# A change to a kernel

A Trainium2 kernel in raw Bass. Each change is traced through the code before it is run; then its result is given, and at the end why.

## The inputs

From the reference program:

~~~python
D_MODEL = 1024
BATCH = 1
SEQ = 256
DEPTH = 2
EPS = 1e-6
GRID_W = 64
D_MIX = D_MODEL
HEAD_DIM = 64
ATT_HEADS = (D_MIX // 2) // HEAD_DIM
ATT_KV_HEADS = 2
ATT_GROUP = ATT_HEADS // ATT_KV_HEADS
ATT_WIDTH = ATT_HEADS * HEAD_DIM
KV_WIDTH = ATT_KV_HEADS * HEAD_DIM
ATT_SCALE = HEAD_DIM ** -0.5
Q_BLOCK = 128
ROPE_THETA = 10000.0
ROPE_AXIS_DIM = HEAD_DIM // 2
HGRN_WIDTH = D_MIX // 4
HGRN_DK = 64
HGRN_DV = 64
HGRN_HEADS = HGRN_WIDTH // HGRN_DV
HGRN_CHUNK = 16
CONV_WIDTH = D_MIX - ATT_WIDTH - HGRN_WIDTH
CONV_KERNEL = 31
CONV_PAD = (CONV_KERNEL - 1) // 2
D_FF = 4 * D_MODEL
IN_COLS = ATT_WIDTH + 2 * KV_WIDTH + 5 * HGRN_WIDTH + 2 * CONV_WIDTH
N_A_LAYERS = DEPTH // 2
N_B_LAYERS = DEPTH - N_A_LAYERS
DN_ALPHA = (2.0 * DEPTH) ** 0.25
DN_BETA = (8.0 * DEPTH) ** -0.25
LN_EPS = 1e-5
HEAD_NORM_EPS = 1e-6
MIX_WIDTH = D_MODEL
MEM_LEN = 256
MEM_HEADS = 4
MEM_HEAD_DIM = D_MODEL // 16
MEM_WIDTH = MEM_HEADS * MEM_HEAD_DIM
GLA_HEADS = 4
GLA_GATE_RANK = 16
def setup_inputs(seed=0):
    out = dict(first_inputs(seed))
    for name, value in second_inputs(seed + 1).items():
        if name != "x":
            out[name + "_2"] = value
    return out
def setup_inputs(seed=0):
    import zlib
    import numpy as np
    out = dict(_drawn_inputs(seed))
    spreads = {}
    factors = {'q_norm': 5.952,
     'k_norm': 6.797,
     'conv_ln_b': 4.442,
     'a_b_gate_2': 8.0,
     'a_norm_g_2': 21.918}
    for name, (base, spread) in spreads.items():
        noise = np.random.default_rng([zlib.crc32(name.encode()), seed]).standard_normal(out[name].shape)
        drawn = base * np.exp(spread * noise) if base else spread * noise
        out[name] = jnp.asarray(drawn.astype(out[name].dtype))
    for name, factor in factors.items():
        out[name] = (out[name] * factor).astype(out[name].dtype)
    return out
~~~

## The kernel

This version passes the check below. Parts that the changes do not touch are left out, as marked.

~~~python
from contextlib import ExitStack
import numpy as np
import concourse.bass as bass
from concourse import mybir
F32 = mybir.dt.float32
BF16 = mybir.dt.bfloat16
F32R = mybir.dt.float32r
I32 = mybir.dt.int32
U32 = mybir.dt.uint32
ALU = mybir.AluOpType
ACT = mybir.ActivationFunctionType
AX = mybir.AxisListType
P = 128
TOK = 256
TT = TOK // P
D = 1024
KT = D // P
DEPTH = 2
HP = 2048
SLOTS = 4
HEAD = 64
# ... lines 22 to 31 left out
GLA_H, GLA_K, GLA_V, GLA_C = 4, 96, 192, 64
MEM_H = 4
# ... lines 34 to 42 left out
PAIRS = KEYS // 2
# ... lines 44 to 57 left out
N_MEM = 2 * DEPTH
N_IN, N_OUT, N_UP, N_DOWN = 10, 4, 16, 16
N_FIRST = N_IN + N_OUT + N_UP + N_DOWN
N_MIX2, N_WQ, N_DENSE, N_SHARED = [11, 10], 8, 2 * PAIRS, 6
N_SECOND = [m + N_OUT + N_WQ + N_DENSE for m in N_MIX2]
HP_FIRST = [N_MEM + l * N_FIRST for l in range(DEPTH)]
HP_SHARED = N_MEM + DEPTH * N_FIRST + N_SECOND[0]
HP_SECOND = [N_MEM + DEPTH * N_FIRST, HP_SHARED + N_SHARED]
# ... lines 66 to 90 left out
        self.eng, self.own, self.count = eng, own, {}
    def mark(self, ins, s=None, n=1):
        s = self.own if s is None else s
        self.count[s.name] = self.count.get(s.name, 0) + n
        ins.then_inc(s, n)
        return self.count[s.name]
    def step(self, ins, s=None):
        s = self.own if s is None else s
        self.eng.wait_ge(s, self.mark(ins, s))
def build(nc, stream, x_in, mem_in, const_in, par_in, lb_in, par2_in, wg2_in, mask_in, lev_in, rows_in, sk_in, out):
    ctx = ExitStack()
    with ctx:
        sems = {}
        def sem(name):
            if name not in sems:
                sems[name] = ctx.enter_context(nc.semaphore(name))
            return sems[name]
# ... lines 108 to 117 left out
        HI = [at(f"hi{i}", [P, HP], F32R) for i in range(SLOTS)]
        LO = [at(f"lo{i}", [P, HP], F32R) for i in range(SLOTS)]
        XH = at("xh", [P, KT, TOK], F32R)
        XL = at("xl", [P, KT, TOK], F32R)
        cst0 = cursor[0]
        CST = at("cst", [P, N_CONST])
        SMALL = at("small", [P, 112])
# ... lines 125 to 157 left out
        PM = at("pm", [P, 3, 2, TOK], off=r1)
# ... lines 159 to 172 left out
        def flat(t):
            return t.rearrange("p a b -> p (a b)")
# ... lines 175 to 178 left out
        MIX2 = at("mix2", [P, KT, TOK])
        KVL = at("kvl", [P, 1024])
        QM = at("qm", [P, 2, TOK])
        PM2 = at("pm2", [P, 2, 2, TOK])
        PT2 = at("pt2", [P, 2, 2, TOK])
        both = cursor[0]
        GO2 = at("go2", [P, TT, 768], off=both)
        GSQ = at("gsq", [P, GLA_V], off=both + 6144)
# ... lines 187 to 189 left out
        GR = at("gr", [P, TT, 768])
        LG = at("lg", [P, 4, TOK])
        KTD = at("ktd", [P, 4, TOK], off=cursor[0] - 4096)
        GO = at("go", [P, TT, 768], off=cursor[0] - 4096)
        RG = at("rg", [P, TT, 768], off=cursor[0] + 2048)
# ... lines 195 to 200 left out
        STA = at("sta", [P, 4, GLA_V])
# ... lines 202 to 254 left out
        AL = [at(f"al{i}", [P, 512], F32R) for i in range(2)]
        G = [at(f"g{i}", [P, STORES, GB, STORE]) for i in range(2)]
        assert cursor[0] <= end
        cursor[0] = hot0
        OB = [at(f"ob{i}", [P, UNIT, KEYS]) for i in range(HOT)]
        OA = [at(f"oa{i}", [P, UNIT, KEYS]) for i in range(HOT)]
        assert cursor[0] <= end
        tab = [nc.dram_tensor(f"gate_table{l}", [STORES, KEYS, KEYS * STORE], F32).ap() for l in range(DEPTH)]
        x_scr = nc.dram_tensor("x_scratch", [P, TT, D], F32).ap()
# ... lines 264 to 270 stand in the diff
        hi_ready, lo_ready, hp_used = sem("hi_ready"), sem("lo_ready"), sem("hp_used")
        read_out = [True] * N_HP
        for l in range(DEPTH):
            for i in range(N_DOWN - 4):
                read_out[HP_FIRST[l] + N_IN + N_OUT + N_UP + i] = False
            for i in range(N_DENSE):
                read_out[HP_DENSE[l] + i] = False
        def reads_before(i):
            return sum(read_out[j] for j in range(i % 4, i, 4))
        def evicted(eng, i, it=0):
            eng.wait_ge(bank_free[i % 4], reads_before(i) + 1 + it)
        block = ctx.enter_context(nc.Block())
        @block.sync
        def _(sp):
            sp.dma_start(X[:], mem_in.rearrange("(t p) d -> p t d", p=P)).then_inc(sem("mem_loaded"), 16)
            for i in range(SLOTS):
# ... lines 287 to 289 left out
            rounds = N_HP // SLOTS
            with sp.Fori(1, rounds) as g:
                for i in range(SLOTS):
                    sp.wait_ge(lo_ready, g * SLOTS + (i + 1 - SLOTS))
                    sp.dma_start(RAW[:, i, :], stream[g * SLOTS + i]).then_inc(raw_loaded[i], 16)
            for i in range(SLOTS * rounds, N_HP):
                sp.wait_ge(lo_ready, i + 1 - SLOTS)
                sp.dma_start(RAW[:, i % SLOTS, :], stream[i]).then_inc(raw_loaded[i % SLOTS], 16)
# ... lines 298 to 300 left out
        def eight_heads_act(act, a, l, extra, between):
            def exps(n):
# ... lines 303 to 307 left out
                for qt in range(2):
                    ins = act.activation(PM[:, n % 3, qt, :], SB[n % 3][:, 256 * qt:256 * qt + 256], ACT.Exp, scale=HEAD ** -0.5,
                                         bias=SMALL[:, c + 2 + qt:c + 3 + qt], accum_out=SMALL[:, c + 4 + qt:c + 5 + qt])
# ... lines 311 to 317 left out
            for n in range(8):
# ... lines 319 to 328 left out
                between(n)
            out_(7)
            act.wait_ge(sem("o_ready"), 8 * l + 8)
        def attention_act(act, a, g0, heads, scale, dst, part, PM=PM, PT=PT, between=lambda n: None, panel=lambda n: None):
            def tail(n):
# ... lines 334 to 336 left out
                panel(n + 1)
# ... lines 338 to 340 left out
            for n in range(heads):
# ... lines 342 to 346 left out
                for qt in range(2):
                    ins = act.activation(PM[:, g % 2, qt, :], M[g % 2][:, 256 * qt:256 * qt + 256], ACT.Exp,
                                         scale=scale, bias=SMALL[:, c + 2 + qt:c + 3 + qt], accum_out=SMALL[:, c + 4 + qt:c + 5 + qt])
                a.mark(ins, sem("exp_ready"))
                if n == 0:
                    panel(0)
                if n >= 1:
                    tail(n - 1)
                between(n)
# ... lines 356 to 358 left out
        def _(act):
            a = Steps(act, sem("act_step"))
            nxt = [0]
            def hi(i, it=0):
                act.wait_ge(raw_loaded[i % SLOTS], 16 * (i // SLOTS + 1) + it * 16)
                if i >= SLOTS:
                    act.wait_ge(hp_used, i + 1 - SLOTS + it * SLOTS)
                act.activation(HI[i % SLOTS][:], RAW[:, i % SLOTS, :], ACT.Copy).then_inc(hi_ready, 1)
            def hi_to(n):
                while nxt[0] < min(n, N_HP):
                    hi(nxt[0])
                    nxt[0] += 1
# ... lines 371 to 382 left out
            def sigmoid(t, signal):
                a.step(act.activation(t, t, ACT.Ln, bias=1.0))
                a.mark(act.activation(t, t, ACT.Exp, scale=-1.0), signal)
            def rms_rows(junk):
                for tt in range(TT):
                    a.step(act.activation(junk[:, tt, :], X[:, tt, :], ACT.Square, accum_out=SMALL[:, tt:tt + 1]))
                rstd(SMALL[:, 2:4], SMALL[:, 0:2], D, EPS, sem("row_rstd"))
# ... lines 390 to 395 left out
            a.step(act.activation(LBS[:, 0:8], LBS[:, 0:8], ACT.Exp), sem("lb_exp"))
# ... lines 397 to 400 left out
            for l in range(DEPTH):
# ... lines 402 to 404 left out
                for i in (2 * l, 2 * l + 1):
                    act.wait_ge(hp_used, i + 1)
                    act.activation(KVM[:, 512 * (i % 2):512 * (i % 2) + 512], PS[i % 4][:], ACT.Copy).then_inc(bank_free[i % 4], 1)
# ... lines 408 to 411 left out
            for l in range(DEPTH):
# ... lines 413 to 418 left out
                act.wait_ge(hp_used, h0)
# ... lines 420 to 422 left out
                def diags(n0, n1):
                    for n in range(n0, n1):
# ... lines 425 to 427 left out
                        a.mark(act.activation(DG[:, n % DIAGS, :], cst("ident"), ACT.Copy, scale=par(l, "cw", n)), sem("diag_ready"))
                def qk_rstd(j):
                    n = 512 if j < 2 else 256
                    act.wait_ge(sem("qss_done"), 3 * l + j + 1)
                    rstd(flat(QK3[:])[:, 512 * j:512 * j + n], M[2][:, 0:n], HEAD, EPS, sem("qrs_ready"))
                for u in range(N_IN):
                    hi_to(h0 + u + 4)
                    i = h0 + u
                    act.wait_ge(hp_used, i + 1)
# ... lines 437 to 447 left out
                    if u in (2, 3, 8):
                        evicted(act, i)
                        sigmoid(EG[:] if u == 8 else E[:, u - 2, :], sem("gates_ready"))
# ... lines 451 to 462 left out
                sigmoid(SCN[:], sem("scn_ready"))
                diags(taps[3], taps[4])
                act.wait_ge(sem("hss_done"), l + 1)
                rstd(TB[:], M[3][:], HEAD, EPS, sem("hrs_ready"))
# ... lines 467 to 469 left out
                def conv_silu(n):
                    if n == 4:
                        act.wait_ge(sem("cvar_done"), l + 1)
                        rstd(XX[:, 1, 0:256], PS[1][:, 256:512], 256, EPS, sem("crs_ready"))
                    elif n == 5:
                        act.wait_ge(sem("cy_ready"), l + 1)
                        a.step(act.activation(EG[:], AC[:], ACT.Exp, scale=-1.0))
                        sigmoid(EG[:], sem("ceg_ready"))
                    elif n == 6:
                        act.wait_ge(sem("mix_ready"), l + 1)
                        a.mark(act.activation(flat(XH[:, 4:8, :]), flat(MIXF[:, 4:8, :]), ACT.Copy), sem("mixh_ready"))
                eight_heads_act(act, a, l, more_diags, conv_silu)
                a.step(act.activation(flat(XH[:, 0:4, :]), flat(MIXF[:, 0:4, :]), ACT.Copy), sem("mixh_ready"))
                h1 = h0 + N_IN + N_OUT
                hi_to(h1 + 2)
                for u in range(4):
                    evicted(act, h1 - 4 + u)
                rms_rows(XS2)
                hi_to(h1 + 3)
                xh_evict(2 + 2 * l, lambda k: par(l, "norm_mlp", k))
                with act.Fori(0, N_UP // 4) as it:
                    for u in range(4):
                        hi(h1 + u + 3, it)
                        act.wait_ge(hp_used, h1 + u + 1 + it * 4)
                        act.wait_ge(sem("hid_ready"), 16 * l + u + 1 + it * 4)
                        act.activation(RB[:, u % 2, :], PS[(h1 + u) % 4][:], ACT.Relu).then_inc(bank_free[(h1 + u) % 4], 1)
                        evicted(act, h1 + u, it)
# ... lines 497 to 499 left out
                hi_to(h1 + N_UP + N_DOWN + 2)
            for l in range(DEPTH):
                s0 = HP_SECOND[l]
                act.wait_ge(sem("x_ready"), 2 * l + 1)
                act.wait_ge(hp_used, HP_SHARED if l > 0 else s0)
# ... lines 505 to 507 left out
                hi_to(HP_SHARED + 2 if l > 0 else s0 + 3)
                xh_evict(5 + 2 * l)
                if l > 0:
                    for u in range(N_SHARED):
                        hi_to(HP_SHARED + u + 4)
                        i = HP_SHARED + u
                        act.wait_ge(hp_used, i + 1)
                        b = PS[i % 4]
# ... lines 516 to 520 left out
                def mixing_panel(u):
                    hi_to(s0 + u + 4)
                    i = s0 + u
                    act.wait_ge(hp_used, i + 1)
                    b = PS[i % 4]
                    if l == 0 and u >= 5:
                        t, j = (GV, u - 5) if u < 8 else (GR, u - 8)
                        ins = act.activation(t[:, :, 256 * j:256 * j + 256], b[:].rearrange("p (t n) -> p t n", t=2), ACT.Copy)
                    else:
                        t = (QM if u == 4 else GQ[:, 2 * u:2 * u + 2, :] if u < 2 else GK[:, 2 * u - 4:2 * u - 2, :]) if l == 0 \
                            else QM if u == 0 else QD[:, 2 * u - 2:2 * u, :]
                        ins = act.activation(flat(t[:] if t is QM else t), b[:], ACT.Copy)
                    ins.then_inc(bank_free[i % 4], 1)
                k96 = slice(0, GLA_K)
                if l == 0:
                    for u in range(4):
                        mixing_panel(u)
                    act.wait_ge(sem("gpre_read"), 1)
                    act.wait_ge(sem("mix_loaded0"), 64)
                    for h in range(4):
                        ins = act.activation(EXA[k96, h, :], M[h // 2][k96, 256 * (h % 2):256 * (h % 2) + 256], ACT.Abs, bias=P2[k96, h:h + 1])
                    a.step(ins)
                    a.step(act.activation(flat(EXB[k96]), flat(EXA[k96]), ACT.Exp, scale=-1.0))
                    a.step(act.activation(flat(EXA[k96]), flat(EXB[k96]), ACT.Ln, bias=1.0), sem("lsig_ready"))
                    mixing_panel(4)
                    act.wait_ge(sem("cum_ready"), 1)
                    a.mark(act.activation(flat(EXA[k96]), flat(B[k96]), ACT.Exp, scale=1.0 / 16))
                    a.mark(act.activation(flat(EXB[k96]), flat(B[k96]), ACT.Exp, scale=-1.0 / 16))
                    a.mark(act.activation(flat(KE[k96]), flat(KE[k96]), ACT.Exp, scale=1.0 / 16))
                    a.step(act.activation(BL[k96], B[k96].rearrange("p h (n c) -> p (h n) c", c=GLA_C)[:, :, GLA_C - 1], ACT.Exp, scale=1.0 / 16), sem("gexp_ready"))
                    mixing_panel(5)
# ... lines 552 to 583 stand in the diff
                        if kt % 2 == 1:
                            a.mark(ins, sem("mix_high0"))
                else:
                    def slot_out(sl):
                        act.wait_ge(sem("dpt_done"), sl + 1)
                        a.mark(act.activation(flat(PTD[:]), M[2][:], ACT.Copy), sem("dpt_ready"))
                        if p1 + sl < N_MIX2[l]:
                            mixing_panel(p1 + sl)
                        act.wait_ge(sem("dpv_done"), sl + 1)
                        a.mark(act.activation(MIX2[:, sl, :], M[3][:, 0:256], ACT.Copy), sem("do_ready"))
                    for n in range(2 * SLOT_H):
                        act.wait_ge(sem("dnb_ready"), n + 1)
                        c = 48 + 2 * (n % 2)
                        a.mark(act.activation(S3[:, n % 2, :], S3[:, n % 2, :], ACT.Exp, scale=KEYS ** -0.5, bias=SMALL[:, c:c + 1],
                                              accum_out=SMALL[:, c + 1:c + 2]), sem("dexp_ready"))
# ... lines 599 to 601 left out
                    mix_high(0, SLOT_H - 1)
                    mix_high(6, 8)
                    slot_out(SLOT_H - 1)
                    act.wait_ge(sem("do_ready"), SLOT_H)
                    mix_high(SLOT_H - 1, SLOT_H)
                    hi_to(s0 + N_MIX2[l] + 3)
                w0 = s0 + N_MIX2[l] + N_OUT
                hi_to(w0 + 3)
                act.wait_ge(sem("ln_var"), 2 * l + 1)
                rstd(SMALL[:, 60:62], SMALL[:, 56:60].rearrange("p (t k) -> p t k", k=2)[:, :, 1], 1, LN_EPS, sem("ln_rstd"))
# ... lines 612 to 617 left out
                hi_to(w0 + 3)
                xh_evict(6 + 2 * l)
                for u in range(N_WQ):
                    hi_to(w0 + u + 4)
                    i = w0 + u
                    act.wait_ge(hp_used, i + 1)
                    act.activation(flat(QP[:, 2 * u:2 * u + 2, :]), PS[i % 4][:], ACT.Copy).then_inc(bank_free[i % 4], 1)
# ... lines 625 to 629 left out
                def gelu(s):
                    act.wait_ge(hp_used, d0 + u_at(s) + 1)
                    if s >= AHEAD:
                        act.wait_ge(sem("al_ready"), s00 + s - AHEAD + 1)
                    elif s == TABLE_END:
                        for i in range(2):
                            act.wait_ge(sem(f"table_stored{i}"), 16 * (STORES // 2) * (l + 1))
                    act.activation(H[:, s % AHEAD, :], PS[s % 4][:], ACT.Gelu).then_inc(sem("ge_ready"), 1)
                def act_high(s):
                    act.wait_ge(sem("a_ready"), s00 + s + 1)
                    if s >= 2:
                        act.wait_ge(hp_used, d0 + v_at(s - 2) + 1)
# ... lines 642 to 653 left out
                for s in range(AHEAD):
                    hi_to(d0 + s + 4)
                    for c in range(2):
                        for k in units_at(s, KT * c, KT * c + KT):
                            table_copy(k)
                    gelu(s)
                    if 1 <= s < 5:
                        side, tt = divmod(s - 1, 2)
                        act.wait_ge(sem("tf_ready"), l + 1)
                        a.mark(act.activation(TFX[:, side, PH * tt:PH * tt + PH, :, :],
                                              TF[:, tt].rearrange("p (h s) k -> p h s k", s=2)[:, :, side, :].unsqueeze(3).to_broadcast([P, PH, TOPK, TOPK]),
                                              ACT.Copy), sem("tfx_ready"))
                    if s == 6:
                        act.wait_ge(sem("gx_shifted"), l + 1)
                        a.step(act.activation(flat(GX[:]), flat(GX[:]), ACT.Exp), sem("gx_ready"))
# ... lines 669 to 690 left out
                rstd(SMALL[:, 60:62], SMALL[:, 56:60].rearrange("p (t k) -> p t k", k=2)[:, :, 1], 1, LN_EPS, sem("ln_rstd"))
        def eight_heads_dve(dve, v, l, between):
            scale = HEAD ** -0.5
            def head_max(n):
# ... lines 695 to 697 left out
                v.step(dve.tensor_scalar(SMALL[:, c + 2:c + 4], SMALL[:, c:c + 2], -scale, None, ALU.mult), sem("nb_ready"))
# ... lines 699 to 712 left out
        def attention_dve(dve, v, g0, heads, scale, PM=PM, between=lambda n: None):
            def head_max(n):
                g = g0 + n
                c = 16 + 8 * (g % 2)
                dve.wait_ge(sem("sc_done"), g + 1)
                v.step(dve.tensor_reduce(SMALL[:, c:c + 2], M[g % 2][:].rearrange("p (q k) -> p q k", q=2), AX.X, ALU.max))
                v.step(dve.tensor_scalar(SMALL[:, c + 2:c + 4], SMALL[:, c:c + 2], -scale, None, ALU.mult), sem("nb_ready"))
            def head_scale(n):
                g = g0 + n
                c = 16 + 8 * (g % 2)
                dve.wait_ge(sem("exp_ready"), g + 1)
                v.step(dve.reciprocal(SMALL[:, c + 6:c + 8], SMALL[:, c + 4:c + 6]))
                for qt in range(2):
                    ins = dve.tensor_scalar(PM[:, g % 2, qt, :], PM[:, g % 2, qt, :], SMALL[:, c + 6 + qt:c + 7 + qt], None, ALU.mult)
                v.step(ins, sem("sm_ready"))
            head_max(0)
            for n in range(heads):
                if n + 1 < heads:
                    head_max(n + 1)
                head_scale(n)
                between(n)
        @block.vector
        def _(dve):
            v = Steps(dve, sem("dve_step"))
            nxt = [0]
            def lo(i, it=0):
                dve.wait_ge(hi_ready, i + 1 + it * 4)
                dve.tensor_tensor(LO[i % SLOTS][:], RAW[:, i % SLOTS, :], HI[i % SLOTS][:].bitcast(F32), ALU.subtract).then_inc(lo_ready, 1)
            def lo_to(n):
                while nxt[0] < min(n, N_HP):
                    lo(nxt[0])
                    nxt[0] += 1
# ... lines 745 to 760 left out
            def residual(h):
                for u in range(4):
# ... lines 763 to 765 left out
                    dve.wait_ge(hp_used, h + 3 + n)
                    xv = X[:, tt, 512 * n:512 * n + 512]
                    dve.tensor_tensor(xv, xv, PS[(h + u) % 4][:], ALU.add).then_inc(bank_free[(h + u) % 4], 1)
# ... lines 769 to 789 left out
            for l in range(DEPTH):
# ... lines 791 to 796 left out
                for d in range(2):
# ... lines 798 to 803 left out
                    dve.wait_ge(sem("dve_step"), v.count["dve_step"])
# ... lines 805 to 812 left out
                def step(st):
                    dve.wait_ge(sem("hsc_done"), 2 * (STEPS * l + st + 1))
                    if st >= 2:
                        dve.wait_ge(sem("hval_done"), 2 * (STEPS * l + st - 1))
                    for j in range(2):
                        sc, ss = M[j][:], SS[:, st % 2, j, :]
                        if st == 0:
                            ins = dve.tensor_tensor(ss.rearrange("p (h i) -> p h i", i=P), sc.rearrange("p (h i) -> p h i", i=P),
                                                    cst("ident").unsqueeze(1).to_broadcast([P, 4, P]), ALU.mult)
                        elif st <= LEVELS:
                            ins = dve.tensor_tensor(ss.rearrange("p (d h i) -> p d h i", d=2, i=64), sc.rearrange("p (d h i) -> p d h i", d=2, i=64),
                                                    LEV[:, st - 1, :, :].unsqueeze(2).to_broadcast([P, 2, 4, 64]), ALU.mult)
                        else:
                            ins = dve.tensor_copy(ss, sc)
                        v.mark(ins, sem("hsm_ready"))
                    if not 1 <= st <= LEVELS:
                        return
                    n = st - 1
                    m, blocks = 1 << n, 2 * TOK >> st
                    for d in range(2):
                        tot = F[:, d, :] if n == 0 else TOT[(n - 1) % 2][:, d, 0:2 * TOK >> n]
                        tot = tot.rearrange("p (b s) -> p b s", s=2)
                        dve.wait_ge(sem("qs_ready"), 2 * ((LEVELS + 1) * l + n) + d + 1)
                        if st < LEVELS:
                            v.mark(dve.tensor_tensor(TOT[n % 2][:, d, 0:blocks], tot[:, :, 0], tot[:, :, 1], ALU.mult))
                        for t, side in ((KS, d), (QS, 1 - d)):
                            x = halves(t[:, d, :], m)[:, :, side, :]
                            ins = dve.tensor_tensor(x, x, tot[:, :, 1 - side].unsqueeze(2).to_broadcast([P, blocks, m]), ALU.mult)
                        v.mark(ins, sem("qs_ready"))
# ... lines 842 to 865 left out
                for j in range(3):
                    n = 2 if j < 2 else 1
                    dve.wait_ge(sem("rot_done"), 3 * l + j + 1)
                    v.step(dve.tensor_tensor(QK[:, 2 * j:2 * j + n, :], M[2][:, 0:256 * n].rearrange("p (a t) -> p a t", t=TOK),
                                             cst("sin").unsqueeze(1).to_broadcast([P, n, TOK]), ALU.mult), sem("rot_read"))
                dve.wait_ge(sem("dve_step"), v.count["dve_step"])
                v.step(dve.tensor_tensor(flat(QK[:]), flat(QK[:]), flat(QK3[:]), ALU.add), sem("qk_ready"))
                def mix_low(a, b, n):
                    dve.wait_ge(sem("mixh_ready"), n)
                    v.step(dve.tensor_tensor(flat(XL[:, a:b, :]), flat(MIXF[:, a:b, :]), flat(XH[:, a:b, :].bitcast(F32)), ALU.subtract), sem("mixl_ready"))
                def other_outputs(n):
# ... lines 877 to 884 left out
                    elif n == 2:
                        dve.wait_ge(sem("diag_used"), 2 * CONV_K * (l + 1))
                        for ct in range(2):
                            c = slice(256 * ct, 256 * ct + 256)
                            v.step(dve.tensor_scalar(AC[:, c], PS[1][:, c], par(l, "cb", ct), None, ALU.add), sem("cy0_ready"))
# ... lines 890 to 906 left out
                    elif n == 6:
                        dve.wait_ge(sem("ceg_ready"), l + 1)
                        v.step(dve.tensor_tensor(flat(MIXF[:, 6:8, :]), AC[:], EG[:], ALU.mult), sem("mix_ready"))
                    elif n == 7:
                        mix_low(4, 8, 2 * l + 1)
                lo_to(h0 + N_IN + N_OUT)
                eight_heads_dve(dve, v, l, other_outputs)
                mix_low(0, 4, 2 * l + 2)
# ... lines 915 to 918 left out
                lo_to(h1 + 3)
# ... lines 920 to 931 left out
                lo_to(h1 + N_UP + N_DOWN + 2)
                residual(h1 + N_UP + N_DOWN - 4)
            STATS = SMALL[:, 64:112].rearrange("p (t c k) -> p t c k", t=TT, k=6)
            def layer_norm(n, chunks):
                for tt in range(TT):
                    ins = dve.bn_aggr(SMALL[:, 56 + 2 * tt:58 + 2 * tt], STATS[:, tt, 0:chunks, :])
                v.step(ins, sem("ln_var"))
                for tt in range(TT):
                    ins = dve.scalar_tensor_tensor(out=X[:, tt, :], in0=X[:, tt, :], scalar=SMALL[:, 56 + 2 * tt:57 + 2 * tt], in1=ROWS[:, 0, :],
# ... lines 941 to 943 left out
                for tt in range(TT):
                    ins = dve.scalar_tensor_tensor(out=X[:, tt, :], in0=X[:, tt, :], scalar=SMALL[:, 60 + tt:61 + tt], in1=ROWS[:, 1, :],
# ... lines 946 to 961 left out
            k96 = slice(0, GLA_K)
            v.mark(dve.memset(SMALL[:, 43:44], 0.0), sem("x_ready"))
            for l in range(DEPTH):
                s0 = HP_SECOND[l]
                xl_evict(5 + 2 * l)
                lo_to(HP_SHARED + 2 if l > 0 else s0 + 3)
                if l == 0:
                    lo_to(s0 + 7)
# ... lines 970 to 974 left out
                    v.step(dve.tensor_copy(flat(SM[:]).rearrange("p (n c) -> p n c", c=GLA_C), cst("gscan").unsqueeze(1).to_broadcast([P, 16, GLA_C])))
# ... lines 976 to 978 left out
                    bc = B[k96].rearrange("p h (n c) -> p (h n) c", c=GLA_C)
                    v.step(dve.tensor_tensor(KE[k96].rearrange("p h (n c) -> p (h n) c", c=GLA_C),
                                             bc[:, :, GLA_C - 1].unsqueeze(2).to_broadcast([GLA_K, 16, GLA_C]), bc, ALU.subtract), sem("cum_ready"))
                    lo_to(s0 + 8)
                    dve.wait_ge(sem("gexp_ready"), 1)
                    v.mark(dve.tensor_tensor(flat(KE[k96]), flat(KE[k96]), flat(GK[k96]), ALU.mult))
                    v.mark(dve.tensor_tensor(flat(KTD[k96]), flat(EXB[k96]), flat(GK[k96]), ALU.mult))
                    v.step(dve.scalar_tensor_tensor(out=flat(QTD[k96]), in0=flat(GQ[k96]), scalar=GLA_K ** -0.5, in1=flat(EXA[k96]),
# ... lines 987 to 1004 stand in the diff
                            dve.wait_ge(sem("oc_done"), ch + 1)
                        for h in range(4):
                            u_ = UC[ch % 2][h // 2][k96, GLA_V * (h % 2):GLA_V * (h % 2) + GLA_V]
                            if ch == 0:
                                ins = dve.tensor_copy(STA[k96, h, :], u_)
                            else:
# ... lines 1011 to 1023 stand in the diff
                        dve.wait_ge(sem("dsc_done"), n + 1)
                        c = 48 + 2 * (n % 2)
                        for g in range(2):
                            w = slice(0, 512) if g == 0 else slice(512, 768)
                            ins = dve.tensor_tensor(S3[:, n % 2, w], M[g][:, 0:w.stop - w.start], DM[:, n % 2, w], ALU.add)
                        v.step(ins, sem("dsc_read"))
                        v.step(dve.tensor_reduce(SMALL[:, 52:53], S3[:, n % 2, :], AX.X, ALU.max))
                        v.step(dve.tensor_scalar(SMALL[:, c:c + 1], SMALL[:, 52:53], -KEYS ** -0.5, None, ALU.mult), sem("dnb_ready"))
                    def slot_sum(n):
# ... lines 1033 to 1037 left out
                        v.mark(dve.reciprocal(SMALL[:, 53:54], SMALL[:, c:c + 1]))
                        v.step(dve.tensor_tensor(S3[:, n % 2, 0:256], S3[:, n % 2, 0:256], S3[:, n % 2, 256:512], ALU.add))
                        v.step(dve.tensor_tensor(S3[:, n % 2, 0:256], S3[:, n % 2, 0:256], S3[:, n % 2, 512:768], ALU.add))
                        v.step(dve.tensor_scalar(o, S3[:, n % 2, 0:256], SMALL[:, 53:54], None, ALU.mult), sem("dsm_ready"))
                    lo_to(s0 + 9)
                    slot_max(0)
                    for n in range(2 * SLOT_H):
                        if n == 4:
                            lo_to(s0 + N_MIX2[l])
# ... lines 1047 to 1049 left out
                lo_to(s0 + N_MIX2[l] + 3)
                if l == 0:
                    for kt in range(6):
                        if kt % 2 == 0:
                            dve.wait_ge(sem("mix_high0"), kt // 2 + 2)
                        v.mark(dve.scalar_tensor_tensor(out=XL[:, kt, :], in0=M[kt // 2][:, 256 * (kt % 2):256 * (kt % 2) + 256], scalar=P2[:, 4 + kt:5 + kt],
                                                        in1=XH[:, kt, :].bitcast(F32), op0=ALU.mult, op1=ALU.subtract))
                else:
                    mix_low(0, SLOT_H - 1, 1)
                    mix_low(6, 8, 2)
                    mix_low(SLOT_H - 1, SLOT_H, 3)
                dve.wait_ge(sem("dve_step"), v.count["dve_step"])
                v.step(dve.memset(SMALL[:, 46:47], 0.0), sem("mix2l_ready"))
                w0 = s0 + N_MIX2[l] + N_OUT
                lo_to(w0)
                for u in range(4):
                    i = s0 + N_MIX2[l] + u
                    n, tt = divmod(u, 2)
                    if u >= 2:
                        lo_to(w0 + u - 1)
                    dve.wait_ge(hp_used, s0 + N_MIX2[l] + 3 + n)
                    xv = X[:, tt, 512 * n:512 * n + 512]
                    dve.scalar_tensor_tensor(out=xv, in0=xv, scalar=DN_ALPHA, in1=PS[i % 4][:], op0=ALU.mult, op1=ALU.add).then_inc(bank_free[i % 4], 1)
                    evicted(dve, i)
# ... lines 1074 to 1077 left out
                lo_to(w0 + 3)
                d0 = w0 + N_WQ
                if l == 0:
                    v.step(dve.tensor_copy(IOT[:], cst("iota")[:, 0:TOPK].unsqueeze(2).to_broadcast([P, TOPK, TOPK])))
# ... lines 1082 to 1087 left out
                for tt in range(TT):
                    two = TS[:, tt].rearrange("p (h s) k -> p h s k", s=2)
                    for a0, a1, b1, c0 in ((0, FULL, TOPK, 0), (FULL, TOPK, NARROW, FULL * TOPK)):
                        shape = [P, PH, a1 - a0, b1]
                        ins = dve.tensor_tensor(CD[:, tt, :, c0:c0 + (a1 - a0) * b1].rearrange("p h (i j) -> p h i j", j=b1),
                                                two[:, :, 0, a0:a1].unsqueeze(3).to_broadcast(shape),
                                                two[:, :, 1, 0:b1].unsqueeze(2).to_broadcast(shape), ALU.add)
# ... lines 1095 to 1097 left out
                v.step(dve.tensor_tensor(GX[:], BS[:], BS[:, :, 0:1].to_broadcast([P, TT * PH, TOPK]), ALU.subtract), sem("gx_shifted"))
                dve.wait_ge(lo_ready, d0 + POOL_LO)
                nxt[0] = d0 + POOL_LO
                lo_to(d0 + POOL_LO + 1)
# ... lines 1102 to 1127 left out
                v.step(dve.tensor_tensor(SEL[:, 2].rearrange("p t (h k) -> p (t h) k", k=TOPK), GX[:],
                                         GSUM[:].unsqueeze(2).to_broadcast([P, TT * PH, TOPK]), ALU.mult), sem("sel_ready"))
# ... lines 1130 to 1132 left out
                def one_hots(k):
# ... lines 1134 to 1137 left out
                    dve.tensor_tensor(oa[:], cst("iota").unsqueeze(1).to_broadcast([P, UNIT, KEYS]),
                                      PB[:, 0, t:t + UNIT].unsqueeze(2).to_broadcast([P, UNIT, KEYS]), ALU.is_equal).then_inc(sem("oa_ready"), 1)
# ... lines 1140 to 1177 left out
                for tt in range(TT):
                    for n in range(2):
                        xv = X[:, tt, 512 * n:512 * n + 512]
                        ins = dve.scalar_tensor_tensor(out=xv, in0=xv, scalar=DN_ALPHA, in1=M[2 * tt + n][:], op0=ALU.mult, op1=ALU.add)
                        count = v.mark(ins)
                for tt in range(TT):
                    for n in range(2):
                        dve.wait_ge(sem("dve_step"), count - 3 + 2 * tt + n)
# ... lines 1186 to 1188 left out
            v.step(dve.memset(SMALL[:, 45:46], 0.0), sem("x_final"))
        @block.gpsimd
        def _(pool):
            for l in range(DEPTH):
# ... lines 1193 to 1195 left out
                for i in range(w0 + 3, d0 + POOL_LO):
                    pool.wait_ge(hi_ready, i + 1)
                    pool.tensor_tensor(LO[i % SLOTS][:], RAW[:, i % SLOTS, :], HI[i % SLOTS][:].bitcast(F32), ALU.subtract).then_inc(lo_ready, 1)
# ... lines 1199 to 1206 left out
        def _(pe):
            def warm(n, bank):
                for _ in range(n):
                    pe.matmul(bank[:, 0:256], cst("ident"), CST[:, 0:256], start=True, stop=True)
# ... lines 1211 to 1219 left out
            def three(out_, ah, al, bh, bl, first, last, **kw):
                pe.matmul(out_, ah, bh, start=first, stop=False, **kw)
                pe.matmul(out_, ah, bl, start=False, stop=False, **kw)
                return pe.matmul(out_, al, bh, start=False, stop=last, **kw)
            def hp_wait(i, it=0, bank=True):
                pe.wait_ge(lo_ready, i + 1 + it * 4)
                if bank and reads_before(i) > 0:
                    pe.wait_ge(bank_free[i % 4], reads_before(i) + it)
            def half(i, modes, it=0, hh=XH, hl=XL, k0=0, first=True, last=True, between=lambda c: None, inst=None):
                hp_wait(i, it, first)
# ... lines 1230 to 1233 left out
                wh, wl = (t[s][:].rearrange("p (k n) -> p k n", k=KT) for t in (HI, LO))
# ... lines 1235 to 1254 left out
                ins.then_inc(hp_used, 1)
                between(1)
            def wide(i, i0, n, hh, hl, k0, first, last):
                pe.wait_ge(lo_ready, i + 1)
                wh, wl = (t[i % SLOTS][:].rearrange("p (k n) -> p k n", k=KT // 2) for t in (HI, LO))
# ... lines 1260 to 1266 left out
                ins.then_inc(hp_used, 1)
# ... lines 1268 to 1301 left out
            for l in range(DEPTH):
# ... lines 1303 to 1395 left out
                def scores(n):
                    part, g = slice(64 * (n // 4), 64 * (n // 4) + 64), 8 * l + n
# ... lines 1398 to 1415 left out
                for n in range(8):
# ... lines 1417 to 1425 left out
                    elif n == 2:
                        over_channels("cy0_ready", AC, 0, "csum_done")
                    elif n == 3:
# ... lines 1429 to 1432 left out
                    elif n == 1:
# ... lines 1434 to 1438 left out
                for u in range(N_OUT):
                    if u == 2:
                        pe.wait_ge(sem("mixl_ready"), 2 * l + 2)
                    wide(h0 + N_IN + u, h0 + N_IN, u % 2, XH, XL, 4 - 4 * (u // 2), u < 2, u >= 2)
# ... lines 1443 to 1451 left out
            k96 = slice(0, GLA_K)
            for l in range(DEPTH):
                s0 = HP_SECOND[l]
                transposes(5 + 2 * l, X, lambda: pe.wait_ge(sem("x_ready"), 2 * l + 1), 22 if l > 0 else 0, PS[3])
                warm(5, PS[3])
# ... lines 1457 to 1459 left out
                def mixing_panel(u):
                    half(s0 + u, "rr" if l == 0 and u >= 5 else "cc", inst=5 if l == 0 and u == 0 else None)
                if l == 0:
                    for u in range(4):
                        mixing_panel(u)
                    evicted(pe, s0)
                    pe.wait_ge(sem("mix_loaded0"), 64)
                    for h in range(4):
                        ins = pe.matmul(M[h // 2][k96, 256 * (h % 2):256 * (h % 2) + 256], WG2[96:112, GLA_K * h:GLA_K * h + GLA_K],
                                        GQ[96:112, 0, :], start=True, stop=True, tile_position=(96, 0))
                    ins.then_inc(sem("gpre_done"), 1)
                    mixing_panel(4)
                    mixing_panel(5)
                    pe.wait_ge(sem("lsig_ready"), 1)
                else:
                    mixing_panel(0)
# ... lines 1476 to 1490 stand in the diff
                            ins = pe.transpose(M[2 + tt][:, GLA_K * h:GLA_K * h + GLA_K], KE[k96, h, P * tt:P * tt + P], cst("ident")[k96, k96])
                    ins.then_inc(sem("ket_done"), 1)
                    for h in range(4):
                        for ch in range(4):
                            c = slice(GLA_C * ch, GLA_C * ch + GLA_C)
                            a_ = GLA_C * (2 * h + ch // 2)
                            ins = pe.matmul(M[0][64 * (ch % 2):64 * (ch % 2) + 64, a_:a_ + GLA_C], KTD[k96, h, c], QTD[k96, h, c], start=True, stop=True)
                    ins.then_inc(sem("gatt_done"), 1)
                    pe.wait_ge(sem("gattm_ready"), 1)
                    pe.wait_ge(sem("ker_ready"), 1)
                    def chunk_keys_values(ch):
                        r, tt = slice(64 * (ch % 2), 64 * (ch % 2) + 64), ch // 2
                        for h in range(4):
# ... lines 1504 to 1514 stand in the diff
                        for h in range(4):
                            o = M[2 + h // 2][r, GLA_V * (h % 2):GLA_V * (h % 2) + GLA_V]
                            ins = pe.matmul(o, ATT[r, 2 * h + tt, :], GV[r, tt, GLA_V * h:GLA_V * h + GLA_V], start=True, stop=(ch == 0))
# ... lines 1518 to 1527 stand in the diff
                            ins = pe.transpose(M[kt // 2][:, c:c + P], GO2[:, tt, P * kt:P * kt + P], cst("ident"))
                    ins.then_inc(sem("got_done"), 1)
                else:
                    def slot_scores(n):
                        if n >= 1:
                            pe.wait_ge(sem("dsc_read"), n)
                        sl, qt = divmod(n, 2)
                        evicted(pe, s0 + 1 + (GROUPS * sl + GROUPS - 1) // 2)
# ... lines 1536 to 1541 left out
                    for sl in range(SLOT_H):
# ... lines 1543 to 1552 left out
                        if p1 + sl < N_MIX2[l]:
                            mixing_panel(p1 + sl)
# ... lines 1555 to 1562 left out
                warm(7, M[3])
                pe.wait_ge(sem("mix2l_ready"), l + 1)
                for u in range(N_OUT):
                    wide(s0 + N_MIX2[l] + u, s0 + N_MIX2[l], u % 2, XH, XL, 4 * (u // 2), u < 2, u >= 2)
                w0 = s0 + N_MIX2[l] + N_OUT
                transposes(6 + 2 * l, X, lambda: pe.wait_ge(sem("x_ready"), 2 * l + 2), 22)
                def head_scores(h):
                    evicted(pe, w0 + h)
# ... lines 1571 to 1594 left out
                def expert_in(i, b, ready, it=0, between=lambda q: None):
# ... lines 1596 to 1598 left out
                    wh, wl = (t[(d0 + i) % SLOTS][:].rearrange("p (k n) -> p k n", k=KT) for t in (HI, LO))
                    for c in range(2):
                        n = slice(P * c, P * c + P)
                        for k in range(KT):
                            between(KT * c + k)
                            ins = three(b[:, 256 * c:256 * c + 256], wh[:, k, n], wl[:, k, n], XH[:, k, :], XL[:, k, :], k == 0, k == KT - 1)
                    ins.then_inc(hp_used, 1)
                def expert_out(i, s, it=0, per=8):
                    pe.wait_ge(lo_ready, d0 + i + 1 + it * per)
                    pe.wait_ge(sem("al_ready"), s00 + s + 1 + it * 4)
                    vh, vl = (t[(d0 + i) % SLOTS][:].rearrange("p (b n) -> p b n", b=2) for t in (HI, LO))
                    for bi in range(2):
                        for tt in range(TT):
                            for n in range(2):
                                c = slice(512 * n, 512 * n + 512)
                                m = slice(256 * bi + P * tt, 256 * bi + P * tt + P)
                                ins = three(M[2 * tt + n][:], AH[s % 2][:, m], AL[s % 2][:, m], vh[:, bi, c], vl[:, bi, c], False, False, skip_group_check=True)
                    ins.then_inc(hp_used, 1)
# ... lines 1617 to 1765 left out
~~~

## The check

Each version is built for the chip and then run in the instruction-level simulator with its race detector on. The run must end, and the outputs must be finite and agree with the reference within bounds. A version can fail by a data race, a semaphore race, a deadlock, NaN or inf, wrong values, a read of memory that it has not written, or a refusal by the build. The simulator fills memory that was never written with NaN and refuses most reads of bytes that still belong to an earlier tile.

## Change 1, to the kernel above

~~~diff
--- before.py
+++ after.py
@@ -264,7 +264,7 @@
         PS = [ctx.enter_context(nc.psum_tensor(f"lin{i}", [P, 512], F32)) for i in range(4)]
         M = [ctx.enter_context(nc.psum_tensor(f"m{i}", [P, 512], F32)) for i in range(4)]
         SB, TB2, OB2 = [M[0], M[1], PS[0]], [PS[2], PS[3]], [M[2], M[3]]
-        UC = [[M[0], M[1]], [PS[0], PS[1]]]
+        UC = [[M[0], M[1]], [PS[(HP_SECOND[0] + 7) % 4], PS[(HP_SECOND[0] + 8) % 4]]]
         mem_scr = nc.dram_tensor("mem_kv_scratch", [DEPTH, P, 1024], F32).ap()
         raw_loaded = [sem(f"raw_loaded{i}") for i in range(SLOTS)]
         bank_free = [sem(f"bank_free{i}") for i in range(4)]
@@ -552,32 +552,43 @@
                 else:
                     mixing_panel(0)
                 p0 = 6 if l == 0 else 1
+                def mem_panel(n):
+                    if n == 0 or n == 2:
+                        mixing_panel(6 + n // 2)
+                def gate_panel(j):
+                    mixing_panel(8 + j)
+                    evicted(act, s0 + 8 + j)
+                    c = slice(256 * j, 256 * j + 256)
+                    a.step(act.activation(RG[:, :, c], GR[:, :, c], ACT.Exp, scale=-1.0))
+                    a.step(act.activation(RG[:, :, c], RG[:, :, c], ACT.Ln, bias=1.0))
+                    a.mark(act.activation(RG[:, :, c], RG[:, :, c], ACT.Exp, scale=-1.0), sem("rsig_ready"))
                 attention_act(act, a, 16 + 4 * l, MEM_H, HEAD ** -0.5, lambda n: MIX2[64 * (n % 2):64 * (n % 2) + 64, 6 + n // 2, :],
                               lambda n: 64 * (n % 2), PM2, PT2,
-                              panel=lambda n: mixing_panel(p0 + n))
+                              panel=mem_panel if l == 0 else lambda n: mixing_panel(p0 + n))
                 p1 = p0 + MEM_H + 1
                 def mix_high(a0, a1):
                     a.mark(act.activation(flat(XH[:, a0:a1, :]), flat(MIX2[:, a0:a1, :]), ACT.Copy), sem(f"mix_high{l}"))
                 if l == 0:
                     mix_high(6, 8)
-                    hi_to(s0 + N_MIX2[l] + 3)
                     act.wait_ge(sem("ket_done"), 1)
                     for tt in range(TT):
                         ins = act.activation(KER[:, tt, :], M[2 + tt][:, 0:384], ACT.Copy)
                     a.step(ins, sem("ker_ready"))
-                    a.step(act.activation(flat(RG[:]), flat(GR[:]), ACT.Exp, scale=-1.0))
-                    sigmoid(flat(RG[:]), sem("rsig_ready"))
                     for ch in range(4):
                         rows = slice(64 * (ch % 2), 64 * (ch % 2) + 64)
                         act.wait_ge(sem("oc_done"), ch + 1)
                         for j in range(2):
                             ins = act.activation(GO[rows, ch // 2, 384 * j:384 * j + 384], M[2 + j][rows, 0:384], ACT.Copy)
                         a.step(ins, sem("go_ready"))
+                        if ch < 2:
+                            gate_panel(ch)
                         for h in range(4):
                             c = 48 + 4 * (ch // 2) + h
                             ins = act.activation(GSQ[rows, :], GO[rows, ch // 2, GLA_V * h:GLA_V * h + GLA_V], ACT.Square, accum_out=SMALL[rows, c:c + 1])
                             a.step(ins)
                     rstd(SMALL[:, 48:56], SMALL[:, 48:56], GLA_V, EPS, sem("grs_ready"))
+                    gate_panel(2)
+                    hi_to(s0 + N_MIX2[l] + 3)
                     act.wait_ge(sem("got_done"), 1)
                     for kt in range(6):
                         ins = act.activation(XH[:, kt, :], M[kt // 2][:, 256 * (kt % 2):256 * (kt % 2) + 256], ACT.Copy, scale=P2[:, 4 + kt:5 + kt])
@@ -987,18 +998,21 @@
                                                     op0=ALU.mult, op1=ALU.mult), sem("gqk_ready"))
                 p0 = s0 + (6 if l == 0 else 1)
                 lo_to(p0 + 3)
-                attention_dve(dve, v, 16 + 4 * l, MEM_H, HEAD ** -0.5, PM2, between=lambda n: lo_to(p0 + 4 + n))
+                attention_dve(dve, v, 16 + 4 * l, MEM_H, HEAD ** -0.5, PM2, between=lambda n: lo_to(min(p0 + 4 + n, s0 + 12) if l == 0 else p0 + 4 + n))
                 def mix_low(a, b, n):
                     dve.wait_ge(sem(f"mix_high{l}"), n)
                     v.mark(dve.tensor_tensor(flat(XL[:, a:b, :]), flat(MIX2[:, a:b, :]), flat(XH[:, a:b, :].bitcast(F32)), ALU.subtract))
                 if l == 0:
-                    lo_to(s0 + N_MIX2[l])
                     mix_low(6, 8, 1)
                     dve.wait_ge(sem("gatt_done"), 1)
                     cm = cst("causal").unsqueeze(1).to_broadcast([P, 8, GLA_C])
                     v.step(dve.scalar_tensor_tensor(out=ATT[:], in0=cm, scalar=3.0e38, in1=M[0][:].rearrange("p (a c) -> p a c", c=GLA_C),
                                                     op0=ALU.mult, op1=ALU.min))
                     v.step(dve.scalar_tensor_tensor(out=ATT[:], in0=cm, scalar=-3.0e38, in1=ATT[:], op0=ALU.mult, op1=ALU.max), sem("gattm_ready"))
+                    def gate(j):
+                        dve.wait_ge(sem("rsig_ready"), j + 1)
+                        c = slice(256 * j, 256 * j + 256)
+                        v.mark(dve.tensor_tensor(RG[:, :, c], RG[:, :, c], GR[:, :, c], ALU.mult))
                     for ch in range(3):
                         dve.wait_ge(sem("uc_done"), ch + 1)
                         if ch > 0:
@@ -1011,13 +1025,17 @@
                                 ins = dve.scalar_tensor_tensor(out=STA[k96, h, :], in0=STA[k96, h, :], scalar=BL[k96, 4 * h + ch:4 * h + ch + 1],
                                                                in1=u_, op0=ALU.mult, op1=ALU.add)
                         v.step(ins, sem("sta_ready"))
-                    dve.wait_ge(sem("rsig_ready"), 1)
-                    v.step(dve.tensor_tensor(flat(RG[:]), flat(RG[:]), flat(GR[:]), ALU.mult))
+                        if ch > 0:
+                            gate(ch - 1)
                     dve.wait_ge(sem("go_ready"), 4)
-                    v.step(dve.tensor_tensor(flat(GO2[:]), flat(GO[:]), flat(RG[:]), ALU.mult))
                     dve.wait_ge(sem("grs_ready"), 1)
-                    go = GO2[:].rearrange("p t (h c) -> p (t h) c", h=4)
-                    v.step(dve.tensor_tensor(go, go, SMALL[:, 48:56].unsqueeze(2).to_broadcast([P, 8, GLA_V]), ALU.mult), sem("gon_ready"))
+                    v.mark(dve.tensor_tensor(GO2[:].rearrange("p t (h c) -> p (t h) c", h=4), GO[:].rearrange("p t (h c) -> p (t h) c", h=4),
+                                             SMALL[:, 48:56].unsqueeze(2).to_broadcast([P, 8, GLA_V]), ALU.mult))
+                    for c in (slice(0, 512), slice(512, 768)):
+                        if c.start > 0:
+                            gate(2)
+                        dve.wait_ge(sem("dve_step"), v.count["dve_step"])
+                        v.step(dve.tensor_tensor(GO2[:, :, c], GO2[:, :, c], RG[:, :, c], ALU.mult), sem("gon_ready"))
                 else:
                     dve.wait_ge(sem("mix_loaded1"), 48)
                     def slot_max(n):
@@ -1476,15 +1494,30 @@
                     pe.wait_ge(sem("mix_loaded1"), 48)
                 evicted(pe, s0 + (4 if l == 0 else 0))
                 p0 = 6 if l == 0 else 1
+                def row_half(u, tt):
+                    i = s0 + u
+                    if tt == 0:
+                        hp_wait(i)
+                    wh, wl = (t[i % SLOTS][:].rearrange("p (k n) -> p k n", k=KT) for t in (HI, LO))
+                    for k in range(KT):
+                        ins = three(PS[i % 4][:, 256 * tt:256 * tt + 256], XH[:, k, P * tt:P * tt + P], XL[:, k, P * tt:P * tt + P],
+                                    wh[:, k, :], wl[:, k, :], k == 0, k == KT - 1)
+                    if tt == 1:
+                        ins.then_inc(hp_used, 1)
+                def mem_panel(n):
+                    if n == 0:
+                        mixing_panel(6)
+                    elif n < 3:
+                        row_half(7, n - 1)
                 attention_pe(16 + 4 * l, MEM_H, lambda n: QM[64 * (n % 2):64 * (n % 2) + 64, n // 2, :],
                              lambda n: KVL[64 * (n % 2):64 * (n % 2) + 64, 256 * (n // 2):256 * (n // 2) + 256],
                              lambda n, kt: KVL[:, 512 + 256 * kt + 64 * n:512 + 256 * kt + 64 * n + 64], lambda n: 64 * (n % 2), PM2, PT2,
-                             panel=lambda n: mixing_panel(p0 + n))
+                             panel=mem_panel if l == 0 else lambda n: mixing_panel(p0 + n))
                 p1 = p0 + MEM_H + 1
                 pe.wait_ge(sem("o_ready"), 16 + MEM_H * (l + 1))
                 if l == 0:
-                    for u in range(4):
-                        evicted(pe, s0 + N_MIX2[l] - 4 + u)
+                    for u in range(4, 8):
+                        evicted(pe, s0 + u)
                     pe.wait_ge(sem("gqk_ready"), 1)
                     for tt in range(TT):
                         for h in range(4):
@@ -1504,11 +1537,8 @@
                             ins = pe.matmul(UC[ch % 2][h // 2][k96, GLA_V * (h % 2):GLA_V * (h % 2) + GLA_V], KER[r, tt, GLA_K * h:GLA_K * h + GLA_K],
                                             GV[r, tt, GLA_V * h:GLA_V * h + GLA_V], start=True, stop=True)
                         ins.then_inc(sem("uc_done"), 1)
-                    chunk_keys_values(0)
-                    for ch in range(4):
+                    def chunk_out(ch):
                         r, tt = slice(64 * (ch % 2), 64 * (ch % 2) + 64), ch // 2
-                        if ch == 0:
-                            chunk_keys_values(1)
                         if ch >= 1:
                             pe.wait_ge(sem("sta_ready"), ch)
                             pe.wait_ge(sem("go_ready"), ch)
@@ -1518,10 +1548,22 @@
                             if ch > 0:
                                 ins = pe.matmul(o, QTD[k96, h, GLA_C * ch:GLA_C * ch + GLA_C], STA[k96, h, :], start=False, stop=True)
                         ins.then_inc(sem("oc_done"), 1)
-                        if ch == 1:
-                            chunk_keys_values(2)
-                    warm(11, M[0])
-                    pe.wait_ge(sem("gon_ready"), 1)
+                    chunk_keys_values(0)
+                    row_half(8, 0)
+                    chunk_out(0)
+                    row_half(8, 1)
+                    row_half(9, 0)
+                    evicted(pe, s0 + 8)
+                    chunk_keys_values(1)
+                    chunk_out(1)
+                    row_half(9, 1)
+                    chunk_keys_values(2)
+                    chunk_out(2)
+                    row_half(10, 0)
+                    chunk_out(3)
+                    row_half(10, 1)
+                    warm(4, M[0])
+                    pe.wait_ge(sem("gon_ready"), 2)
                     for kt in range(6):
                         for tt in range(TT):
                             c = 256 * (kt % 2) + P * tt
~~~

### Trace

1. Hunks in order.
 - `UC`: the odd pair moves from PS[0], PS[1] to PS[(HP_SECOND[0]+7)%4], PS[(HP_SECOND[0]+8)%4].
 - ACT, l=0: the attention callback becomes `mem_panel`, which takes panels 6 and 7 only. Panels 8 to 10 move to `gate_panel(j)` (GR, RG, `rsig_ready`), and `hi_to(s0 + N_MIX2[l] + 3)` moves late.
 - DVE: the `between` of the attention is capped at s0+12, and `lo_to(s0 + N_MIX2[l])` is removed.
 - DVE gating: `gate(j)` works by 256-column slices, and `gon_ready` is raised twice.
 - PE attention: `row_half` and `mem_panel`, with waits on panels 4 to 7.
 - PE chunks: panels 8 to 10 are interleaved with `chunk_out` and `chunk_keys_values`, and PE then waits for `gon_ready` 2.

2. Constants. N_IN+N_OUT+N_UP+N_DOWN = 46 and N_MEM = 4, so HP_SECOND[0] = 4+92 = 96 = s0. Panel u has bank u%4: 6→2, 7→3, 8→0, 9→1, 10→2. The new odd UC pair is PS[3], PS[0], the banks of panels 7 and 8.

3. Is UC[1] overwritten while a panel is unread? PE waits `evicted` for panels 4 to 7 before the chunks, which covers PS[3]. `evicted(pe, s0 + 8)` stands right before `chunk_keys_values(1)`, which covers PS[0]. Panel 9 uses PS[1] and panel 10 uses PS[2], neither of them in UC. The banks are disjoint; this closes.

4. Does `chunk_keys_values(2)` overwrite M[0], M[1] too soon? It follows `chunk_out(1)`, which waits `sta_ready` 1, and DVE raises that after reading UC[0] for ch=0. The earlier attention scores in M[0] are covered by `gattm_ready`. This closes.

5. Order of `hp_used`. PE ends panel 6 at panel(0), panel 7 at panel(2) (the `tt == 1` half), and panels 8, 9, 10 in the chunk section. The Trainium skill states that matmuls complete in program order, so the counts s0+7 to s0+11 arrive in panel order. ACT reads panel 7 at its own panel(2), the same index. Closed.

6. Supply of high parts from ACT. `mixing_panel(u)` first calls `hi_to(s0 + u + 4)`, which creates HI for indices up to s0+u+3.
 - Before the attention, `mixing_panel(5)`: `hi_to(s0+9)`, last index s0+8.
 - panel(0): `mixing_panel(6)`, `hi_to(s0+10)`, last index s0+9.
 - panel(1): nothing.
 - panel(2): `mixing_panel(6 + 2 // 2)` = 7, `hi_to(s0+11)`, last index s0+10, so `hi_ready` = s0+11 = 107.
 - panel(3), panel(4): nothing.
 The next call is `gate_panel(0)`: `mixing_panel(8)`, `hi_to(s0+12)`, the first to make index s0+11. It sits in the chunk loop after `act.wait_ge(sem("oc_done"), ch + 1)` with ch=0.

7. Demand for high parts on DVE. `lo(i)` waits `hi_ready` ≥ i+1. With p0 = s0+6 in the DVE block, `between=lambda n: lo_to(min(p0 + 4 + n, s0 + 12))` gives:
 - n=0: `lo_to(s0+10)`, last index s0+9, needs 106: supplied at ACT panel(0).
 - n=1: `lo_to(s0+11)`, last index s0+10, needs 107: supplied at ACT panel(2).
 - n=2: `lo_to(s0+12)`, last index s0+11, needs `hi_ready` ≥ 108.
 - n=3: min(s0+13, s0+12) = s0+12, nothing new.
 The old pairing was exact: ACT panel(2) was `mixing_panel(8)` with `hi_to(s0+12)`. Now ACT panel(2) stops at s0+11 while DVE still asks for s0+12.

8. Could n=1 itself be stuck? It needs ACT panel(2), which runs in `tail(1)`, called in the head loop at n=2. `attention_dve` issues `head_max(2)` and `head_scale(1)` before between(1), so DVE has raised `nb_ready` for head 2 and `sm_ready` for head 1 by then. The visible needs of ACT up to there are met. The inside of `tail` and of `attention_pe` is left out; between(2) fails whether or not this one passes.

9. Could something else raise `hi_ready` to 108? `hi` is the printed producer, called through `hi_to` and in the `Fori` of the first layers. `attention_act` is defined outside the scalar block, where `hi_to` is not in scope, so its left-out lines can reach it only through `panel` or `between`; `between` keeps its empty default. Might `nxt` be ahead already? `hi(s0+11)` waits `hp_used` ≥ s0+8, which is met only when PE has finished panel 7, so it cannot have run before the attention. GpSimd only makes LO, from w0+3 on. No other source is printed.

10. Following the cycle. DVE stops in between(2), after `head_scale(2)` and `head_max(3)`. `head_scale(3)` is behind it on the same queue, so the fourth `sm_ready` of this attention is never raised. Beyond that, `gattm_ready` is raised by DVE only after `attention_dve` returns. PE has `pe.wait_ge(sem("gattm_ready"), 1)` before `chunk_keys_values(0)` and `chunk_out(0)`, and `oc_done` 1 comes from `chunk_out(0)`. ACT needs `oc_done` 1 before `gate_panel(0)` makes HI index s0+11. So DVE waits for ACT, ACT for PE, PE for DVE. Even if ACT and PE finish the attention, this loop stands.

11. Could the removed `hi_to(s0 + N_MIX2[l] + 3)` have broken it? It stood after `mix_high(6, 8)` and before `ket_done`; it now stands after `gate_panel(2)`, deeper behind `oc_done`. No printed ACT line between panel(2) and `gate_panel(0)` makes another HI.

12. Remaining places, briefly. `gate(0)` follows `sta_ready` for ch=1 and waits `rsig_ready` 1, which ACT raises after go_ready 1. `gon_ready` is counted twice and waited at 2. The GO2 products are ordered by a `dve_step` wait. GR and RG slices match panel by panel. No fault was met here.

13. Weighing. The loop of step 10 is on every schedule, because each engine's queue runs in order and the count 108 has no reachable producer. It is reached before any new UC or gating access. The forecast is a hang in the first memory attention of the second stage.

Verdict before the run: it deadlocks (chance of passing: 4 in 100).

### Result

The version deadlocked.

~~~text
DeadlockException: Deadlock detected!
simulate(): machine quiescent with 14 timeline(s) still parked — deadlock:
  Core 0: PE waits for DVE, DVE waits for ACT, ACT waits for PE.
  The program has branches, so an instruction said to be still to come may never run.
  Core 0: PE is stuck at I-12360 (EventSemaphore, just before kernel.py:1304): sm_ready (Sem204) is 19 and must be >= 20. DVE I-4823 (TensorScalarPtr, kernel.py:737) would add 1, but comes 3 instructions after I-4818, where DVE is stuck; 4 more instructions would add t
~~~

## Trying a fix

Steps 7 and 10 found it: the cap `s0 + 12` parks DVE, so `sm_ready` stays 19, short of 20; the message is cut there. The repair caps at `s0 + 11`. Behind it, `mix_high(6, 8)` and `mix_low(6, 8, 1)` overwrite `XH`, `XL` before panels 8–10 read them: both move.

~~~diff
--- before.py
+++ after.py
@@ -570,5 +570,4 @@
                     a.mark(act.activation(flat(XH[:, a0:a1, :]), flat(MIX2[:, a0:a1, :]), ACT.Copy), sem(f"mix_high{l}"))
                 if l == 0:
-                    mix_high(6, 8)
                     act.wait_ge(sem("ket_done"), 1)
                     for tt in range(TT):
@@ -589,4 +588,5 @@
                     rstd(SMALL[:, 48:56], SMALL[:, 48:56], GLA_V, EPS, sem("grs_ready"))
                     gate_panel(2)
+                    mix_high(6, 8)
                     hi_to(s0 + N_MIX2[l] + 3)
                     act.wait_ge(sem("got_done"), 1)
@@ -999,10 +999,9 @@
                 p0 = s0 + (6 if l == 0 else 1)
                 lo_to(p0 + 3)
-                attention_dve(dve, v, 16 + 4 * l, MEM_H, HEAD ** -0.5, PM2, between=lambda n: lo_to(min(p0 + 4 + n, s0 + 12) if l == 0 else p0 + 4 + n))
+                attention_dve(dve, v, 16 + 4 * l, MEM_H, HEAD ** -0.5, PM2, between=lambda n: lo_to(min(p0 + 4 + n, s0 + 11) if l == 0 else p0 + 4 + n))
                 def mix_low(a, b, n):
                     dve.wait_ge(sem(f"mix_high{l}"), n)
                     v.mark(dve.tensor_tensor(flat(XL[:, a:b, :]), flat(MIX2[:, a:b, :]), flat(XH[:, a:b, :].bitcast(F32)), ALU.subtract))
                 if l == 0:
-                    mix_low(6, 8, 1)
                     dve.wait_ge(sem("gatt_done"), 1)
                     cm = cst("causal").unsqueeze(1).to_broadcast([P, 8, GLA_C])
@@ -1037,4 +1036,5 @@
                         dve.wait_ge(sem("dve_step"), v.count["dve_step"])
                         v.step(dve.tensor_tensor(GO2[:, :, c], GO2[:, :, c], RG[:, :, c], ALU.mult), sem("gon_ready"))
+                    mix_low(6, 8, 1)
                 else:
                     dve.wait_ge(sem("mix_loaded1"), 48)
~~~

ACT supplies `hi_ready` 107 at panel(2), which `lo_to(s0 + 11)` needs, and that covers panel 10. Index s0+11 waits for the later `lo_to(s0 + N_MIX2[l] + 3)`. `gate_panel(2)` waits for panel 10 on `hp_used`, so `XH` and `XL` are free when overwritten; `mix_high0` still counts that copy first. The risk left is in hidden overlays or in the left-out attention lines, and it looks small. Chance of passing: 86 in 100.

The patched version passed the check.

The run confirms that both edits together end the hang and give right values; the patched version was not run on a chip. It cures the fault and keeps the split panels. No run tested the `mix_high` and `mix_low` moves alone. Given up is making the low part of s0+11 inside the attention. ACT's unused panel(3) could call `hi_to(s0 + 12)` instead, which likely keeps the old cap but is untested.

## Why change 1 failed

The rule comes from the code: `lo(i)` waits until `hi_ready` reaches i+1, and each engine stops at its first unmet wait. Before the change, ACT's panel(n) of this attention made the high part that DVE's between(n) asked for, for n from 0 to 3. A chip would hang too: by the printed code no other increment can arrive, and the Trainium skill's hang-debugging page lists unsatisfiable semaphore waits as a cause.

The second rule: `XH` and `XL` may be overwritten only after the last panel has read them. Before the change, ACT's `mixing_panel(10)` in the attention waited on `hp_used` for that panel, ahead of `mix_high(6, 8)`.

The trace in hindsight. The forecast of a deadlock was right, and steps 6 and 7 decided it. The message settles step 8's doubt about the left-out `tail`: at 19, `sm_ready` has been raised for the third head, which comes after between(1) on DVE.

Step 12 is false in "No fault was met here". In the failing version ACT's `mix_high(6, 8)` comes before `ker_ready`, and DVE's `mix_low(6, 8, 1)` before `gattm_ready`. PE waits for both signals before `row_half(8, 0)`, so panels 8 to 10 would have read k = 6 and 7 from overwritten `XH` and `XL`. With the cap alone repaired, wrong values would be expected; no run showed this alone. The patched version does not have this fault.

To carry over. When calls that produce something move later on one engine, recount, for each wait on the other engine, how many the first engine can produce without needing anything that comes after that wait. Then check that no buffer the moved work still reads is overwritten before its new place.
